# Two adaLN-modulated layers: recurrence and convolution, then attention, each with MLP

A Trainium2 kernel in Tile, and a series of changes to it. Each change is traced through the code, then its result is given.

The kernel keeps eight [128, 512] tiles of `x` in SBUF and runs a first layer of gated recurrence, convolution and MLP, then a second layer of attention and MLP. Weights and activations are split into a high and a low F32R tile, and `mm3` adds three PE products of them into a PSUM bank; ACT makes the high parts and DVE the low parts. `start()` and the attention phase describe their work as `Graph` operations over `Handle` and `Ring` objects, and `Graph.run` calls each operation's function in the order in which it places it. Inside `manual_schedule` the listed engines keep that order, while the framework sets the semaphores and gives a tile its slot at its first write. Some rings of the attention phase are seeded with tiles that earlier code still holds, so that a new tile is placed only after the readers of the one it replaces.

## The inputs

The reference program's inputs, by name, type and shape:

~~~text
x: float32 [1, 512, 1024]
c: float32 [1, 1024]
ada_w: float32 [2, 1024, 6144]
ada_b: float32 [2, 6144]
norm_mix: float32 [2, 1024]
norm_mlp: float32 [2, 1024]
w_in_ab: float32 [1, 1024, 3584]
conv_w: float32 [1, 3, 512]
hg_norm: float32 [1, 512]
lb_logits: float32 [3, 512]
w_out_ab: float32 [1, 1024, 1024]
w_qkv: float32 [1, 1024, 3072]
q_norm: float32 [1, 64]
k_norm: float32 [1, 64]
w_out_c: float32 [1, 1024, 1024]
mlp_w1: float32 [2, 1024, 4096]
mlp_w2: float32 [2, 4096, 1024]
~~~

## The kernel

This version passes the check below. Parts that the changes do not touch are left out, as marked.

~~~python
import heapq
import math
import numpy as np
import concourse.bass as bass
from concourse import mybir
F32 = mybir.dt.float32
F32R = mybir.dt.float32r
PAT = mybir.dt.bfloat16
BF16 = mybir.dt.bfloat16
I32 = mybir.dt.int32
U8 = mybir.dt.uint8
AF = mybir.ActivationFunctionType
ALU = mybir.AluOpType
PSUM = bass.MemoryType.PSUM
P = 128
T = 512
NT = 8
EPS = 1e-6
RK = -1024.0 / 27.0
RN = -2.0
S_NMIX, S_NMLP, S_ADAB, S_CONV, S_HGN, S_LB, S_QN, S_KN, S_END = 0, 16, 32, 128, 140, 144, 156, 157, 158
C_ID, C_O32, C_HS, C_SEL4, C_KEEP = 0, 128, 160, 192, 320
C_SEL, C_LVL, C_END = 320, 832, 1280
ORDER0 = "x0 c x1 x2 r x3 s x4 x5 x6 x7 a0 b0 w0 a1 b1 w1 a2 b2 w2 a3 b3 w3 a4 b4 w4 a5 b5 w5 a6 b6 w6 a7 b7 w7"
CB0 = 8.8
NSQ, NHALF, WARM = 6, 2, ((1.0, 0.213, 19), (8.0, 0.107, 6), (11.0, 0.107, 12))
PARTS = ((0, 1), (2, 3, 4), (5, 6, 7))
STEPS = ((4.5, 7.0, 3.4, 2.5, 2.2, 2.5, 3.5, 2.5, 2.2, 2.5), (3.4, 8.5, 2.8, 2.5, 2.5, 2.8, 2.5, 2.5, 2.5, 2.5))
SHIFT1, SCALE1, GATE1, SHIFT2, SCALE2, GATE2 = range(6)
def constants():
    c = np.zeros((P, C_END), np.float32)
    c[:, C_ID:C_ID + P] = np.eye(P)
    c[:, C_O32:C_O32 + 32] = 1.0 / 128
    for j in range(2):
        c[64 * j:64 * j + 64, C_HS + 16 * j:C_HS + 16 * j + 16] = 1.0 / 64
        c[j:4:2, C_SEL4 + 64 * j:C_SEL4 + 64 * j + 64] = 1.0
    for g in range(4):
        c[32 * g, C_SEL + g * P:C_SEL + g * P + 64] = 1.0
        c[32 * g + 16, C_SEL + g * P + 64:C_SEL + (g + 1) * P] = 1.0
    s = np.arange(P)[:, None]
    t = np.arange(P)[None, :]
    for i in range(7):
        m = 1 << i
        full = (s // (2 * m) == t // (2 * m)) & (s % (2 * m) < m)
        c[:, C_LVL + 64 * i:C_LVL + 64 * (i + 1)] = full[:, np.arange(P) % (2 * m) >= m]
    return c
class Handle:
    def __init__(self, ring=None, t=None):
        self.ring, self.t, self.root, self.birth = ring, t, self, None
        self.writer, self.readers, self.users, self.end = None, [], 0, 0.0
    def parts(self, n=2):
        return [Part(self) for _ in range(n)]
class Part:
    def __init__(self, root):
        self.root, self.writer, self.readers = root, None, []
    @property
    def t(self):
        return self.root.t
class Ring:
    def __init__(self, make, n):
        self.make, self.slots, self.at, self.gate = make, [None] * n, 0, None
    def new(self):
        return Handle(self)
class Op:
    def __init__(self, eng, dur, fn, prio, at, lat):
        self.eng, self.dur, self.fn, self.prio, self.ready, self.lat = eng, dur, fn, prio, at, lat
        self.succ, self.pending, self.handles, self.births, self.placed = [], 0, [], [], False
class Graph:
    LAT, SELF = 0.3, 0.07
    def __init__(self, tol, **free):
        self.ops, self.tol, self.free = [], tol, free
    def op(self, eng, dur, fn, r=(), w=(), prio=1, at=-9.0, lat=None, after=()):
# ... lines 73 to 96 left out
    def wait(self, o, deps):
        for d in dict.fromkeys(deps):
            if d is not o:
                d.succ.append(o)
                o.pending += 1
    def chain(self, ops):
        for a, b in zip(ops, ops[1:]):
            self.wait(b, [a])
# ... lines 105 to 117 left out
    def run(self):
        free, cands, left = self.free, {}, len(self.ops)
        for i, o in enumerate(self.ops):
            o.seq = i
            if not o.pending:
                cands.setdefault(o.eng, []).append(o)
        while left:
            best = None
            for eng, os in cands.items():
                at = [(t, o) for o in os for t in [self.start_of(o, free.get(eng, 0.0))] if t is not None]
                if at:
                    t0 = min(t for t, o in at)
                    t, o = min(((t, o) for t, o in at if t <= t0 + self.tol), key=lambda c: (c[1].prio, c[1].seq))
                    if best is None or t < best[0]:
                        best = t, o
            if best is None:
# ... lines 134 to 136 left out
            for h in o.births:
                r = h.ring
                r.slots[r.at] = h
                h.t = r.make(r.at)
                r.at = (r.at + 1) % len(r.slots)
            o.fn()
            o.placed = True
# ... lines 144 to 147 left out
            for d in o.succ:
                d.ready = max(d.ready, end + (o.lat if d.eng != o.eng else self.SELF if o.eng != "PE" else 0.0))
                d.pending -= 1
                if not d.pending:
                    cands.setdefault(d.eng, []).append(d)
            left -= 1
def act_us(n, psum=False, column=False):
    return 0.094 + n * 0.000833 - 0.042 * psum + 0.093 * column
def dve_us(n):
    return 0.068 + n * 0.00104
def trunk(tc, x_d, c_d, rep_d, small_d, const_d, ada_d, ws_d, win_d, wv_d, woab_d, w1_d, w2_d, wqk_d, wvc_d, woc_d, out_d):
    nc = tc.nc
    act, dve, pool_e, pe, sync = nc.scalar, nc.vector, nc.gpsimd, nc.tensor, nc.sync
    from contextlib import ExitStack
    es = ExitStack()
    def pool(name, space=None, stack=es):
        kw = {} if space is None else {"space": space}
        return stack.enter_context(tc.tile_pool(name=name, bufs=1, reuse_waits="tile", **kw))
    base = pool("base")
    wp = pool("wp")
    x = [base.tile([P, T], F32, name=f"x{i}", tag=f"x{i}") for i in range(NT)]
    small = base.tile([P, S_END], F32, name="small")
    cons = base.tile([P, C_KEEP], F32, name="cons")
    modr = base.tile([P, 96], F32, name="modr")
    modc = base.tile([P, 96], F32, name="modc")
    gsc = base.tile([P, 32], F32, name="gsc")
    lb = base.tile([P, 12], F32, name="lb")
    sel = base.tile([P, 512], F32R, name="sel")
    lvl = base.tile([P, 7 * 64], U8, name="lvl")
    ident = cons[:, C_ID:C_ID + P]
    ones = base.tile([P, P], F32, name="ones")
    o32 = cons[:, C_O32:C_O32 + 32]
    hs = cons[:, C_HS:C_HS + 32]
    sel4 = base.tile([4, P], F32R, name="sel4")
    def halves():
        return (slice(0, 256), slice(256, 512))
    H = halves()
    TN = 2.0
    FULL = slice(0, 512)
    def raw_w(src):
        raw = wp.tile([P, 1024], F32, name="wraw", tag="raw", bufs=3)
        sync.dma_start(raw, src)
        return raw
    def split_w(raw, of=None):
        new = lambda n, tag: of[0].tile([P, 1024], F32R, name=n, tag=tag) if of else wp.tile([P, 1024], F32R, name=n, tag=n, bufs=4)
        hi, lo = [new(n, of and of[1 + i]) for i, n in enumerate(("whi", "wlo"))]
        act.copy(hi, raw)
        dve.tensor_tensor(lo, raw, hi.bitcast(F32), op=ALU.subtract)
        return hi, lo
    def load_w(src, of=None):
        return split_w(raw_w(src), of)
    def mm3(ps, w, wc, h, hs, start, stop):
        whi, wlo = w[0][:, wc], w[1][:, wc]
        pe.matmul(ps, whi, h[0][:, hs], start=start, stop=False)
        pe.matmul(ps, whi, h[1][:, hs], start=False, stop=False)
        pe.matmul(ps, wlo, h[0][:, hs], start=False, stop=stop)
    def ks(k):
        return slice(k * P, (k + 1) * P)
    def split(t_, hi, lo, sl=FULL):
        act.copy(hi[:, sl], t_[:, sl])
        dve.tensor_tensor(lo[:, sl], t_[:, sl], hi[:, sl].bitcast(F32), op=ALU.subtract)
    def rsqrt(ms, m, c, y):
        dve.tensor_scalar(m, ms, EPS, None, op0=ALU.add)
        rsqrt_of(m, c, y)
# ... lines 212 to 221 left out
    LS = 2.0 ** -44
    eps_b = base.tile([P, 1], F32, name="eps_b")
    ls_b = base.tile([P, 1], F32, name="ls_b")
    def rsqrt_act(ms, a, y):
        act.activation(a, ms, AF.Ln, scale=LS, bias=eps_b)
        act.activation(y, a, AF.Exp, scale=-0.5, bias=ls_b)
        rsqrt_step(ms, a, y)
    def rsqrt_step(ms, a, y):
        dve.scalar_tensor_tensor(a, ms, EPS, y, op0=ALU.add, op1=ALU.mult)
        dve.tensor_tensor(a, a, y, op=ALU.mult)
        dve.scalar_tensor_tensor(y, a, -3.0, y, op0=ALU.add, op1=ALU.mult)
    def log_exp_tables():
        tc.keep_in_program_order(act.preload_act_table_set("natural_log_exp_and_others"))
# ... lines 235 to 240 left out
    def acc():
        return mps.tile([P, T], F32, name="acc", tag="acc", bufs=4)
    def lv():
        return mps.tile([P, T], F32, name="lv", tag="lv", bufs=2)
    def misc():
        return mps.tile([P, T], F32, name="misc", tag="misc", bufs=2)
    sacc = [acc() for _ in range(4)] + [lv() for _ in range(2)]
    msp = [misc()[:, :256] for _ in range(2)]
    sacc += [misc() for _ in range(2)]
    cb = adap.tile([P, 1024], F32, name="cb")
    start_s = ExitStack()
    start_s.enter_context(tc.manual_schedule(engines={mybir.EngineType.PE, mybir.EngineType.DVE, mybir.EngineType.Activation,
                                                      mybir.EngineType.SP}))
    dve.memset(eps_b, LS * EPS)
    dve.memset(ls_b, 0.5 * math.log(LS))
    dve.memset(ones, 1.0 / 1024)
    zeros = mp.tile([P, 256], BF16, name="zeros")
    dve.memset(zeros, 0.0)
    log_exp_tables()
    c8 = mp.tile([8, P], F32, name="c8")
    s8 = mp.tile([P, P], F32, name="s8", tag="T256")
    rep8 = mp.tile([P, 1024], F32, name="rep8", tag="Ft")
# ... lines 263 to 265 left out
    mx, ex, rs = lb[:, 8:12], base.tile([P, 12], F32, name="lbe"), lb[:, 4:8]
    gain = adap.tile([P, 32], F32, name="gain")
    adb = adap.tile([P, 96], F32, name="adb")
# ... lines 269 to 275 left out
    def lower_bound():
        dve.tensor_tensor(mx, lg[0], lg[1], op=ALU.max)
        dve.tensor_tensor(mx, mx, lg[2], op=ALU.max)
        for r in range(3):
            dve.tensor_tensor(ex[:, 4 * r:4 * r + 4], lg[r], mx, op=ALU.subtract)
    def lower_bound_end():
        dve.tensor_tensor(rs, ex[:, 0:4], ex[:, 4:8], op=ALU.add)
        dve.tensor_tensor(rs, rs, ex[:, 8:12], op=ALU.add)
        dve.reciprocal(rs, rs)
        dve.tensor_tensor(lb[:, 0:4], ex[:, 0:4], rs, op=ALU.mult)
        dve.tensor_scalar(lb[:, 4:8], lb[:, 0:4], -1.0, 1.0, op0=ALU.mult, op1=ALU.add)
    def late_constants():
        ctmp = wp.tile([P, 1024], F32, name="ctmp", tag="raw", bufs=3)
        act.dma_start(ctmp[:, :C_END - C_SEL], const_d[:, C_SEL:C_END])
        act.copy(sel, ctmp[:, 0:512])
        act.copy(sel4, cons[0:4, C_SEL4:C_SEL4 + P])
        act.copy(lvl, ctmp[:, 512:512 + 7 * 64])
    def ada_dot(l, v, f, raw):
        scr = adap.tile([P, 1024], BF16, name="ascr", tag="ascr", bufs=1)
        col = l * 48 + v * 8 + f
        dve.tensor_tensor_reduce(out=scr, in0=raw, in1=cb, scale=1.0, scalar=0.0, op0=ALU.mult, op1=ALU.add,
                                 accum_out=modr[:, col:col + 1])
    def ada_piece(l, v, f):
        ada_dot(l, v, f, raw_w(ada_d[l, v, f]))
# ... lines 300 to 309 left out
    def mcol(l, v, f):
        c = l * 48 + v * 8 + f
        return modc[:, c:c + 1]
# ... lines 313 to 317 left out
    def background(n):
        for _ in range(min(n, len(todo))):
            l, v, f = todo.pop(0)
            ada_piece(l, v, f)
            if f == 7:
                ada_done(l, v, 0, 8)
    hT = [None] * NT
    def new_h():
        for i in range(NT):
            hT[i] = (base.tile([P, T], F32R, name=f"hh{i}", tag=f"hh{i}"), base.tile([P, T], F32R, name=f"hl{i}", tag=f"hl{i}"))
    def h_tile(i, y, sl, l, which, ysl):
        t_ = base.tile([P, T], F32, name="nt", tag="nt", bufs=2)
# ... lines 330 to 334 left out
    class Norm:
        def __init__(self, l, which, direct):
            self.l, self.which, self.direct = l, which, direct
            self.acc, self.begun, self.sq = None, set(), {}
        def add(self, o, sl):
            hs = [h for h in H if sl.start <= h.start < sl.stop]
            if o not in self.direct and not self.begun.intersection(h.start for h in hs):
                if self.acc is None:
                    self.acc = base.tile([P, T], F32, name="nss", tag="nss")
                self.begun.update(h.start for h in hs)
                act.activation(self.acc[:, sl], x[o][:, sl], AF.Square)
                return
            q = base.tile([P, T], F32, name="nsq", tag="nsq", bufs=2)
            act.activation(q[:, sl], x[o][:, sl], AF.Square)
            if o in self.direct:
                for h in hs:
# ... lines 351 to 353 left out
        def finish(self, ps, hf):
            sl = H[hf]
            parts = [self.acc] + [self.sq[o, sl.start] for o in self.direct]
            for i, q in enumerate(parts):
                pe.matmul(ps, ones, q[:, sl], start=(i == 0), stop=(i == len(parts) - 1))
            a = base.tile([P, 256], F32, name="na", tag="na")
            y = base.tile([P, 256], F32, name="ny", tag="ny", bufs=2)
            rsqrt_act(ps, a, y)
            for i in range(NT):
                h_tile(i, y, sl, self.l, self.which, slice(0, 256))
    def x_add(o, ps, sl, l, v):
        dve.scalar_tensor_tensor(x[o][:, sl], ps, mcol(l, v, o), x[o][:, sl], op0=ALU.mult, op1=ALU.add)
    new_h()
    def start():
        S = Graph(0.1, SP=1.65, ACT=1.9, DVE=0.95)
        H_ = Handle
        def on(eng, us, fn, r=(), w=(), prio=0, **kw):
            return S.op(eng, us, fn, r, w, prio, **kw)
        def on_dve(n, *a, **kw):
            return on("DVE", dve_us(n), *a, **kw)
        def on_act(n, *a, psum=False, column=False, **kw):
            return on("ACT", act_us(n, psum, column), *a, **kw)
        def load(us, tile_, src, h, eng=sync, **kw):
            return on("SP", us, lambda: eng.dma_start(tile_() if callable(tile_) else tile_, src), (), (h,), lat=0.95, **kw)
        hx, hc, hs8, hrep, hsm = [H_() for _ in range(NT)], H_(), H_(), H_(), H_()
        loads = []
        def load_x(i):
            loads.append(load(0.73, x[i], x_d[i], hx[i]))
        raws, whis, wlos = [Ring(lambda k, n=n, dt=dt, b=b: wp.tile([P, 1024], dt, name=n, tag=n, bufs=b), b)
                            for n, dt, b in (("raw", F32, 3), ("whi", F32R, 4), ("wlo", F32R, 4))]
        er = {v: Ring(lambda k, v=v: mp.tile([P, 1024], F32, name="eraw", tag=f"y{2 * k + (v == SHIFT1)}"), 2) for v in (SCALE1, SHIFT1)}
        nts = Ring(lambda k: base.tile([P, T], F32, name="nt", tag="nt", bufs=2), 2)
        ews, ws = {}, {}
        def load_e(v, f):
            h = ews[v, f] = er[v].new()
            loads.append(load(1.46, lambda: h.t, ada_d[0, v, f], h))
        def load_s(f, src=None):
            h = ws[f] = raws.new()
            loads.append(load(1.46, lambda: h.t, ws_d[f] if src is None else src, h))
        for what in ORDER0.split():
            if what == "c":
                loads.append(load(0.05, c8, c_d, hc))
            elif what == "r":
                loads.append(load(0.3, rep8[0:8], rep_d, hrep))
            elif what == "s":
                loads.append(load(0.25, small, small_d, hsm))
            elif what[0] == "x":
                load_x(int(what[1]))
            elif what[0] == "w":
                load_s(int(what[1]))
            else:
                load_e(SCALE1 if what[0] == "a" else SHIFT1, int(what[1]))
        load_s(8, wv_d[0])
        loads.append(load(0.46, cons, const_d[:, :C_KEEP], H_()))
        order = [on("PE", us, lambda: pe.matmul(sacc[5][:, :256], zeros[:, :P], zeros, start=True, stop=True), (), (), 9, at=t0)
                 for t0, us, n in WARM for _ in range(n)]
        on_act(128, lambda: act.activation(s8[0:8], c8, AF.Exp, scale=-1.0), (hc,), (hs8,), -1)
        on("DVE", 1.3, lambda: (dve.tensor_scalar(s8[0:8], s8[0:8], 1.0, None, op0=ALU.add), dve.reciprocal(s8[0:8], s8[0:8]),
                                dve.tensor_tensor(s8[0:8], s8[0:8], c8, op=ALU.mult)), (hc,), (hs8,), -1)
        hcb, hps = H_().parts(), [H_() for _ in range(8)]
        for j in range(2):
            on("PE", 1.3 - 0.45 * j, lambda j=j: [pe.matmul(sacc[j][:, ks(k)], rep8[:, ks(4 * j + k)], s8, start=(k == 0), stop=(k == 3),
                                                  skip_group_check=True) for k in range(4)], (hs8, hrep), (hps[j],))
            if j == 0:
                on_act(T, lambda: act.copy(cb[:, :T], sacc[0]), (hps[0],), (hcb[0],), psum=True, at=CB0)
            else:
                on_dve(T, lambda: dve.tensor_copy(cb[:, T:], sacc[1]), (hps[1],), (hcb[1],))
        hcol = H_()
        on_dve(300, prepare_columns, (hsm,), (hcol,), 3)
        hlb = H_()
        on("DVE", 0.6, lower_bound, (hsm,), (hlb,), 3, at=30.0)
        on("ACT", 0.2, lambda: act.activation(ex, ex, AF.Exp), (), (hlb,), 3)
        on("DVE", 0.8, lower_bound_end, (), (hlb,), 3)
        sqa = base.tile([P, T], F32, name="nss", tag="nss")
        hsq = H_(t=sqa)
        sqs = Ring(lambda k: base.tile([P, T], F32, name="nsq", tag="nsq", bufs=2), 2)
        sq_tags = Ring(lambda k: mp.tile([P, T], F32, name="sqt", tag=f"vt{k}") if k < 4 else
                       mp.tile([P, 2, T], F32, name="sqt", tag=("F2", "Q2", "A", "Kt")[k - 4])[:, 0], 8)
        parts = []
        for i in range(NT):
            if i == 0:
                on_act(T, lambda: act.activation(sqa, x[0], AF.Square), (hx[0],), (hsq,))
            elif i < NSQ:
                q = sq_tags.new()
                on_act(T, lambda i=i, q=q: act.activation(q.t, x[i], AF.Square), (hx[i],), (q,), -1)
                on_dve(T, lambda q=q: dve.tensor_tensor(sqa, sqa, q.t, op=ALU.add), (q, hsq), (hsq,), -1)
            else:
                q = sqs.new()
                on_act(T, lambda i=i, q=q: act.activation(q.t, x[i], AF.Square), (hx[i],), (q,), -1)
                parts.append(q)
        parts.append(hsq)
        hm = [H_() for _ in range(2)]
        for n, q in enumerate(parts):
            for hf, sl in enumerate(H):
                on("PE", 0.43, lambda n=n, q=q, hf=hf, sl=sl: pe.matmul(msp[hf], ones, q.t[:, sl], start=(n == 0),
                                                                          stop=(n == len(parts) - 1)), (q,), (hm[hf],))
        a0 = mp.tile([P, T], F32, name="a0", tag="u0")
        y0 = mp.tile([P, 2, T], F32, name="y0", tag="Qt")[:, 0]
        ha, hy = [H_() for _ in range(2)], [H_() for _ in range(2)]
        for hf, sl in enumerate(H):
            on_act(256, lambda hf=hf, sl=sl: act.activation(a0[:, sl], msp[hf], AF.Ln, scale=LS, bias=eps_b), (hm[hf],), (ha[hf],),
                   psum=True, column=True)
            on_act(256, lambda sl=sl: act.activation(y0[:, sl], a0[:, sl], AF.Exp, scale=-0.5, bias=ls_b), (ha[hf],), (hy[hf],),
                   column=True)
            on_dve(1140, lambda hf=hf, sl=sl: rsqrt_step(msp[hf], a0[:, sl], y0[:, sl]), (hm[hf],), (ha[hf], hy[hf]),
                   hf)
        for k in range(NT):
            hsc, hsh = H_(), H_()
            for v, h in ((SCALE1, hsc), (SHIFT1, hsh)):
                e = ews[v, k]
                on_dve(1024, lambda v=v, e=e, k=k: ada_dot(0, v, k, e.t), (e, *hcb), (h,), 1)
            on_dve(8, lambda k=k: dve.scalar_tensor_tensor(gsc[:, k:k + 1], modr[:, 8 + k:9 + k], adb[:, 8 + k:9 + k], gain[:, k:k + 1],
                                                           op0=ALU.add, op1=ALU.mult), (hcol,), (hsc,), -1)
            on_dve(8, lambda k=k: dve.tensor_tensor(modc[:, k:k + 1], modr[:, k:k + 1], adb[:, k:k + 1], op=ALU.add), (hcol,), (hsh,), -1)
            t_, hh_, hl_ = nts.new(), [H_() for _ in range(2)], [H_() for _ in range(2)]
            tp_ = t_.parts()
            cuts = [(hf, sl, (hf,)) for hf, sl in enumerate(H)] if k < NHALF else [(0, FULL, (0, 1))]
            for hf, sl, fs in cuts:
                n = sl.stop - sl.start
                on_dve(n + 54, lambda k=k, t_=t_, sl=sl: dve.scalar_tensor_tensor(
                    t_.t[:, sl], x[k][:, sl], gsc[:, k:k + 1], y0[:, sl], op0=ALU.mult, op1=ALU.mult),
                    (hx[k], hsc, *[hy[f] for f in fs]), [tp_[f] for f in fs], -1 if k == 0 and hf == 0 else 0)
                on_act(n, lambda k=k, t_=t_, sl=sl: act.activation(hT[k][0][:, sl], t_.t[:, sl], AF.Identity, bias=modc[:, k:k + 1]),
                       (hsh, *[tp_[f] for f in fs]), [hh_[f] for f in fs], 0, column=True)
            on_dve(T + 54, lambda k=k, t_=t_: dve.scalar_tensor_tensor(
                hT[k][1], t_.t, modc[:, k:k + 1], hT[k][0].bitcast(F32), op0=ALU.add, op1=ALU.subtract),
                (hsh, *tp_, *hh_), hl_, 0)
            w = weights_of(S, on_act, on_dve, ws[k], whis.new(), wlos.new())
            for n, (wi, hi_) in enumerate(((0, 0), (1, 0), (0, 1))):
                h = hl_ if hi_ else hh_
                if k == NT - 1:
                    break
                for hf, sl, fs in cuts if not hi_ else [(0, FULL, (0, 1))]:
                    order.append(on("PE", 8 * 0.000417 * (sl.stop - sl.start), lambda k=k, wi=wi, hi_=hi_, sl=sl, w=w: [pe.matmul(
                        sacc[j][:, sl], w[wi].t[:, ks(j)], hT[k][hi_][:, sl], start=(k == 0 and wi == 0 and hi_ == 0 and sl.start == 0),
                        stop=False, skip_group_check=True) for j in range(8)], (w[wi], *[h[f] for f in fs]), hps, 1))
            else:
                continue
            for j in range(8):
                order.append(on("PE", 0.64, lambda k=k, j=j, w=w: [pe.matmul(
                    sacc[j], w[wi].t[:, ks(j)], hT[k][hi_], start=False, stop=(hi_ == 1), skip_group_check=True)
                    for wi, hi_ in ((0, 0), (1, 0), (0, 1))], (*w, *hh_, *hl_), (hps[j],), 1))
        wv0 = weights_of(S, on_act, on_dve, ws[8], whis.new(), wlos.new())
        S.chain(order)
        S.chain(loads)
        S.run()
        return wv0[0].t, wv0[1].t
    def weights_of(S, on_act, on_dve, raw, hi, lo):
        on_act(1024, lambda: act.copy(hi.t, raw.t), (raw,), (hi,), 1)
        on_dve(1024, lambda: dve.tensor_tensor(lo.t, raw.t, hi.t.bitcast(F32), op=ALU.subtract), (raw, hi), (lo,), 1)
        return hi, lo
    wv0 = start()
    start_s.close()
    late_constants()
    order_s = ExitStack()
    order_s.enter_context(tc.manual_schedule(engines={mybir.EngineType.PE}))
    clk, heap, count = [0.0], [], [0]
    def later(delay, fn):
        count[0] += 1
        heapq.heappush(heap, (clk[0] + delay, count[0], fn))
    def run_due(t):
        clk[0] = max(clk[0], t)
        heapq.heappop(heap)[2]()
    def run(gen):
        for dt in gen:
            clk[0] += dt
            while heap and heap[0][0] <= clk[0]:
                run_due(0.0)
    def flush():
        while heap:
            run_due(heap[0][0])
    def steps(gen):
        def go():
            for d in gen:
                later(d, go)
                return
        go()
    Ft = mp.tile([P, 2, T], F32, name="Ft", tag="Ft")
    Qt = mp.tile([P, 2, T], F32, name="Qt", tag="Qt")
    silu = [None] * 4
    def do_hf(ps, F_, j, h):
        act.activation(F_[:, j], ps, AF.Sigmoid)
        dve.tensor_scalar(F_[:, j], F_[:, j], lb[:, 4 + h:5 + h], lb[:, h:h + 1], op0=ALU.mult, op1=ALU.add)
    def do_hg(ps, h):
        silu[h] = mp.tile([P, T], F32, name=f"silu{h}", tag=f"silu{h}")
        act.activation(silu[h], ps, AF.Sigmoid)
        dve.tensor_tensor(silu[h], ps, silu[h], op=ALU.mult)
# ... lines 541 to 544 left out
    F2 = mp.tile([P, 2, T], F32, name="F2", tag="F2")
    Q2 = mp.tile([P, 2, T], F32, name="Q2", tag="Q2")
# ... lines 547 to 550 left out
    vt = [mp.tile([P, T], F32, name=f"vt{t}", tag=f"vt{t}") for t in range(4)]
# ... lines 552 to 569 left out
    def lin(i, use, *args):
        ps = acc()
        w = load_w(win_d[i])
        for k in range(NT):
            mm3(ps, w, ks(k), hT[k], FULL, k == 0, k == NT - 1)
            yield 0.64
        use(ps, *args)
    osb = [None] * 4
    def hgrn_pair(hp, F_, Q_):
        K_ = mp.tile([P, 2, T], F32, name="Kt", tag="Kt")
# ... lines 580 to 583 left out
        A = mp.tile([P, 2, T], F32, name="A", tag="A")
        q01 = [mp.tile([P, 4, 2, 64], F32, name=f"q01{j}", tag=f"A2{j}") for j in range(2)]
        def second(t_, j, m):
            return t_[:, j].rearrange("p (c n two m) -> p c n two m", c=4, two=2, m=m)[:, :, :, 1, :]
        def q01_copy(i):
            for j in range(2):
                act.copy(q01[j][:, :, i].rearrange("p c (n m) -> p c n m", m=1 + i), second(Q_, j, 1 + i))
# ... lines 591 to 634 left out
        for i in range(1, 9):
# ... lines 636 to 642 left out
            if i < 8:
                nt = mp.tile([P, n], F32, name=f"T{n}", tag=f"T{n}")
# ... lines 645 to 653 left out
            if i == 7:
                A2 = [mp.tile([P, 768], F32, name=f"A2{j}", tag=f"A2{j}") for j in range(2)]
# ... lines 656 to 670 left out
        for j in range(2):
# ... lines 672 to 683 left out
            osb[h] = mp.tile([P, T], F32, name=f"osb{h}", tag=f"osb{h}")
# ... lines 685 to 688 left out
    def o_norm():
        yield 2.0
        rows = misc()
        for h in range(4):
            q = base.tile([P, T], F32, name="nsq", tag="nsq", bufs=2)
# ... lines 694 to 697 left out
        mc = mp.tile([P, 2, T], F32, name="mc", tag="Kt")
        e = mp.tile([P, 2, T], F32, name="e", tag="Ft")[:, 0]
        rsqrt(rows, mc[:, 0], mc[:, 1], e)
        ehl = mp.tile([P, 2, T], F32R, name="ehl", tag="Qt")
        split(e, ehl[:, 0], ehl[:, 1])
        yield 12.0
        for h in range(4):
# ... lines 705 to 708 left out
            hgn = base.tile([P, 1], F32, name=f"hgn{h}")
# ... lines 710 to 712 left out
            yh = mp.tile([P, T], F32R, name="ybh", tag=f"vt{h}")
            if h == 0:
                yl01 = mp.tile([P, 2, T], F32R, name="ybl", tag="A")
            yl = yl01[:, h] if h < 2 else mp.tile([P, T], F32R, name="ybl", tag=f"A2{h - 2}")
# ... lines 717 to 725 left out
    def conv(i):
        p3 = []
        for r in range(3):
            yield from lin(4 + 3 * i + r, p3.append)
            background(1)
            if r == 0:
                cv = mp.tile([P, T], F32, name="cv", tag="cv", bufs=2)
                act.copy(cv, p3[0])
            elif r == 1:
                u = mp.tile([P, T + 2], F32, name="u", tag="u")
# ... lines 736 to 742 left out
        yy = mp.tile([P, 2, T], F32R, name="yy", tag=f"y{i}")
# ... lines 744 to 753 left out
    def proj(os, w, sl):
        ps = [acc()[:, :sl.stop - sl.start] for _ in os]
        for part in (order[:4], order[4:]):
            for i, o in enumerate(os):
                for k in part:
                    mm3(ps[i], w[i], ks(k), y[k], sl, k == order[0], k == order[-1])
                    yield 0.00125 * (sl.stop - sl.start)
        for i, o in enumerate(os):
            x_add(o, ps[i], sl, 0, GATE1)
            nrm.add(o, sl)
    HALVED = (4, 5, 6, 7)
    PLACES = {5: (mp, "F2", "Q2"), 6: (mp, "Ft", "Kt")}
    run(proj((0, 1, 2), [load_w(woab_d[o]) for o in (0, 1, 2)], FULL))
    for o in range(3, HALVED[0]):
        run(proj((o,), [load_w(woab_d[o])], FULL))
    ws = {o: load_w(woab_d[o], PLACES.get(o)) for o in HALVED}
    for hf in range(2):
        for o in HALVED:
            run(proj((o,), [ws[o]], H[hf]))
        if hf == 0:
            new_h()
            later(TN, lambda: nrm.finish(misc()[:, :256], 0))
    flush()
    mps_s.close()
# ... lines 778 to 780 left out
    def acc(n=T):
        bank[0] += 1
        b = (bank[0] - 1) % 8
        return pp.tile([P, T], F32, name=f"b{b}", tag=f"b{b}")[:, :n]
    def mlp(l, last, hp, head):
        hid = [None] * 16
        def relu2(j, ps):
            hid[j] = (hp.tile([P, T], F32R, name="hidh", tag=f"hidh{j}"), hp.tile([P, T], F32R, name="hidl", tag=f"hidl{j}"))
            r = hp.tile([P, T], F32, name="relu", tag="relu", bufs=2)
            act.activation(r, ps, AF.Relu)
            s_ = hp.tile([P, T], F32, name="relu2", tag="relu2", bufs=2)
            act.activation(s_, r, AF.Square)
            split(s_, *hid[j])
        nrm = Norm(1, 0, (6, 7)) if not last else None
        for hb in range(2):
            j0 = 0
            if hb == 0:
                hid[:3], j0 = head, 3
            for j in range(j0, 16):
                w = load_w(w1_d[l, hb * 16 + j])
                ps = acc()
                for k in range(NT):
                    mm3(ps, w, ks(k), hT[k], FULL, k == 0, k == NT - 1)
                relu2(j, ps)
                if j > 5:
                    background(2)
            hk = list(hid)
            for o in range(8 if hb == 0 else 5):
                ps = acc()
                for c in range(2):
                    w = load_w(w2_d[l, hb, o, c])
                    for k in range(8):
                        mm3(ps, w, ks(k), hk[c * 8 + k], FULL, c == 0 and k == 0, c == 1 and k == 7)
                x_add(o, ps, FULL, l, GATE2)
                if hb == 1:
                    if last:
                        sync.dma_start(out_d[o], x[o])
                    else:
                        nrm.add(o, FULL)
                if hb == 0:
                    background(3)
        if not last:
            log_exp_tables()
        ps, banks = {}, {}
        for o in range(5, 8):
            w = load_w(w2_d[l, 1, o, 0])
            for hf in range(2):
                banks[bank[0] % 8] = o, hf
                ps[o, hf] = acc(256)
                for k in range(8):
                    mm3(ps[o, hf], w, ks(k), hk[k], H[hf], k == 0, False)
        return nrm, ps, banks, hk[8:], [load_w(w2_d[l, 1, o, 1]) for o in range(5, 8)]
    def mlp_head(l, nin, hp):
        w = [load_w(w1_d[l, j]) for j in range(3)]
        later(TN, lambda: nin.finish(acc(256), 1))
        hid = [(hp.tile([P, T], F32R, name="hidh", tag=f"hidh{j}"), hp.tile([P, T], F32R, name="hidl", tag=f"hidl{j}"))
               for j in range(3)]
        def head(hf):
            ps = [acc(256) for _ in range(3)]
            for k in range(NT):
                for j in range(3):
                    mm3(ps[j], w[j], ks(k), hT[k], H[hf], k == 0, k == NT - 1)
                yield 0.96
            for j in range(3):
                r = hp.tile([P, T], F32, name="relu", tag="relu", bufs=2)
                act.activation(r[:, :256], ps[j], AF.Relu)
                s_ = hp.tile([P, T], F32, name="relu2", tag="relu2", bufs=2)
                act.activation(s_[:, H[hf]], r[:, :256], AF.Square)
                split(s_, *hid[j], H[hf])
        run(head(0))
        flush()
        run(head(1))
        return hid
    m_s = ExitStack()
    hp = pool("mlp0", stack=m_s)
    nin, ps_t, banks, hk_t, w_t = mlp(0, False, hp, mlp_head(0, nrm, hp))
    flush()
    background(100)
    order_s.close()
    order_s.enter_context(tc.manual_schedule(engines={mybir.EngineType.PE, mybir.EngineType.DVE, mybir.EngineType.Activation,
                                                      mybir.EngineType.SP}))
    at_s, ap = ExitStack(), None
    G = Graph(1e-6, SP=-9.0)
    def ring(where, shape, dt, name, n=1):
        return Ring(lambda k: (where() if callable(where) else where).tile(shape, dt, name=name, tag=name, bufs=n), n)
    def bank_ring(bs):
        r = Ring(lambda k: pp.tile([P, T], F32, name=f"b{bs[k]}", tag=f"b{bs[k]}"), len(bs))
        for k, b in enumerate(bs):
            if b in banks:
                r.slots[k] = tail[banks[b]]
        return r
    tail = {k: Handle(t=t_) for k, t_ in ps_t.items()}
    free_b = [b for b in range(8) if b not in banks] + [b for hf in range(2) for b in banks if banks[b][1] == hf]
    miscs, accs, zts = bank_ring(free_b[:2]), bank_ring(free_b[2:4]), bank_ring(free_b[4:])
    raws, whis, wlos = ring(wp, [P, 1024], F32, "raw", 3), ring(wp, [P, 1024], F32R, "whi", 4), ring(wp, [P, 1024], F32R, "wlo", 4)
    w_tail = [(Handle(t=hi), Handle(t=lo)) for hi, lo in w_t]
    whis.slots[1:], wlos.slots[1:] = [w[0] for w in w_tail], [w[1] for w in w_tail]
    nsqs, nts, nys = ring(base, [P, T], F32, "nsq", 2), ring(base, [P, T], F32, "nt", 2), ring(base, [P, 256], F32, "ny", 2)
    nass = ring(base, [P, 256], F32, "na")
    def in_ap(shape, dt, name, n=1):
        r = ring(lambda: ap, shape, dt, name, n)
        ap_rings.append(r)
        return r
    ap_rings = []
    om_t, be_t = [None] * 3, [None] * 3
    def one_tile(ts, i):
        r = Ring(lambda k: ts[i], 1)
        ap_rings.append(r)
        return r
# ... lines 890 to 892 left out
    rows_ = in_ap([P, T], F32, "rows")
    rrs = [in_ap([P, 16], F32, f"r{i}", n) for i, n in enumerate((2, 1, 3, 3))]
    yts = in_ap([P, 16], F32R, "yt", 2)
    xh = {(o, hf): Handle() for o in range(NT) for hf in range(2)}
    new_h()
    def h_parts(tiles):
        ps = [(hi.parts(), lo.parts()) for hi, lo in tiles]
        return [[(hi[hf], lo[hf]) for hi, lo in ps] for hf in range(2)]
    hh = h_parts([[Handle(t=t_) for t_ in hl] for hl in hT])
    def on_act(n, fn, r, w, prio=1, psum=False, column=False, **kw):
        return G.op("ACT", act_us(n, psum, column), fn, r, w, prio, **kw)
    def on_dve(n, fn, r, w, prio=1, **kw):
        return G.op("DVE", dve_us(n), fn, r, w, prio, **kw)
    def on_pe(dur, fn, r, w, prio=0, **kw):
        return G.op("PE", dur, fn, r, w, prio, **kw)
    kg, hkg = base.tile([P, 1], F32, name="kg"), Handle()
    def k_gain():
        dve.tensor_scalar(kg, small[:, S_QN:S_QN + 1], 0.125 / (RK * RK), None, op0=ALU.mult)
        dve.tensor_tensor(kg, kg, small[:, S_KN:S_KN + 1], op=ALU.mult)
    on_dve(100, k_gain, (), (hkg,), 1)
    UNITS = ((1, 0), (2,), (3,))
    def spans_of(i):
        spans, off = [], 0
        for i, b in enumerate(UNITS[i]):
            spans.append((b, off, off + i, P * (b + 1)))
            off += P * (b + 1)
        return spans, off, off + len(spans)
    pats = []
    def open_attention():
# ... lines 922 to 925 left out
        pat, at = ap.tile([P, 2568], PAT, name="pat"), 0
        pool_e.memset(pat, 0.0)
        for i in range(3):
# ... lines 929 to 934 left out
            for ts, name in ((om_t, "om"), (be_t, "be")):
                ts[i] = ap.tile([P, 2 * nw], F32, name=f"{name}{i}")
# ... lines 937 to 945 left out
    def mm3h(ps, cut, w, wc, hs_, hs, start, stop, n, **kw):
        h = hs_[0]
        def fn():
            mm3(cut(ps.t), (w[0].t, w[1].t), wc, (h[0].t, h[1].t), hs, start, stop)
        return on_pe(3 * (n * 0.000417 + 0.002), fn, w + tuple(a for h_ in hs_ for a in h_), (ps,), 1, **kw)
    class NormTasks:
        def __init__(self, direct, acc=None, begun=()):
            self.direct, self.acc, self.sq, self.begun = direct, (acc or ring(base, [P, T], F32, "nss").new()).parts(), {}, set(begun)
        def add(self, o, hf):
# ... lines 955 to 964 left out
            on_act(256, lambda: act.activation(acc.t[:, sl], x[o][:, sl], AF.Square), (xh[o, hf],), (acc,), 0)
    def finish(parts, hf, l, which, table, at=-9.0):
        sl, ps, a, y = H[hf], miscs.new(), nass.new(), nys.new()
        for i, q in enumerate(parts):
            on_pe(0.44, lambda i=i, q=q: pe.matmul(ps.t[:, :256], ones, q.t[:, sl], start=(i == 0), stop=(i == len(parts) - 1)),
                  (q,), (ps,), 0, at=at)
        m = lambda: ps.t[:, :256]
        on_act(256, lambda: act.activation(a.t, m(), AF.Ln, scale=LS, bias=eps_b), (ps,), (a,), 0, psum=True, column=True, after=table)
        on_act(256, lambda: act.activation(y.t, a.t, AF.Exp, scale=-0.5, bias=ls_b), (a,), (y,), 0, column=True)
        on_dve(256, lambda: dve.scalar_tensor_tensor(a.t, m(), EPS, y.t, op0=ALU.add, op1=ALU.mult), (ps, y), (a,), 0)
        on_dve(256, lambda: dve.tensor_tensor(a.t, a.t, y.t, op=ALU.mult), (y, a), (a,), 0)
        on_dve(256, lambda: dve.scalar_tensor_tensor(y.t, a.t, -3.0, y.t, op0=ALU.add, op1=ALU.mult), (a, y), (y,), 0)
        for i in range(NT):
            t_, g, sh = nts.new(), l * 16 + which * 8 + i, mcol(l, SHIFT1 if which == 0 else SHIFT2, i)
            hi, lo = hh[hf][i]
            on_dve(310, lambda i=i, t_=t_, g=g: dve.scalar_tensor_tensor(t_.t[:, sl], x[i][:, sl], gsc[:, g:g + 1], y.t,
                   op0=ALU.mult, op1=ALU.mult), (xh[i, hf], y), (t_,), 0)
            on_act(256, lambda t_=t_, sh=sh, hi=hi: act.activation(hi.t[:, sl], t_.t[:, sl], AF.Identity, bias=sh), (t_,), (hi,), 0,
                   column=True)
            on_dve(310, lambda t_=t_, sh=sh, hi=hi, lo=lo: dve.scalar_tensor_tensor(lo.t[:, sl], t_.t[:, sl], sh,
                   hi.t[:, sl].bitcast(F32), op0=ALU.add, op1=ALU.subtract), (t_, hi), (lo,), 0)
# ... lines 986 to 1017 left out
        def flip():
            for b in bs:
                pe.transpose(col.t[:, 64 * b:64 * b + 64], row.t[64:, ks(b)], ident[64:, 64:])
# ... lines 1021 to 1025 left out
    def qk_norm(p):
# ... lines 1027 to 1034 left out
        def flip():
            for b in range(4):
                pe.transpose(tr.t[0:4, ks(b)], yt.t[:, 4 * b:4 * b + 4].bitcast(F32), ident)
# ... lines 1038 to 1042 left out
        for j in range(2):
            me, other = slice(64 * j, 64 * j + 64), slice(64 - 64 * j, 128 - 64 * j)
            K_ = stks.new()
# ... lines 1046 to 1054 left out
        def logits(j):
            for b, off, _, n in spans:
                zz, kk = z[j].t[:, off:off + max(256, n)], K_[j].t[:, :max(256, n)]
                pe.matmul(zz, Q_[j].t[:, ks(b)], kk, start=(off == 0), stop=False, skip_group_check=True)
                pe.matmul(zz, Q_[j].t[:, ks(4 + b)], kk, start=False, stop=True, skip_group_check=True)
# ... lines 1060 to 1076 left out
            def flip(j=j, tp=tp):
                for b, off, to, n in spans:
                    for c in range(b + 1):
                        o_ = off + P * c
                        w0 = j * nw + to + P * c
                        pe.transpose(tp.t[:, o_:o_ + P], be.t[:, w0:w0 + P], ident)
# ... lines 1083 to 1136 left out
    LATE = (1, 2)
# ... lines 1138 to 1152 left out
    def by_half(hf, n):
        return [(k, s) for k in range(NT) for s in range(n)] if hf == 0 else [(k, s) for s in range(n) for k in range(NT)]
# ... lines 1155 to 1178 left out
    def units(*pairs):
        for p in pairs:
            for i in range(3):
                om, be = unit_z(p, i)
                unit_t(be, i)
                unit_a(be, p, i)
# ... lines 1185 to 1199 left out
    def open_mlp():
        nonlocal h1
        at_s.close()
        h1 = pool("mlp1", stack=m_s1)
    used = [o for o in G.ops if any(h.ring in ap_rings for h in o.handles)]
    gate = G.op("HOST", 0.0, open_mlp, after=used)
    def in_h1(dt, name, n=1):
        r = ring(lambda: h1, [P, T], dt, name, n)
        r.gate = gate
        return r
# ... lines 1210 to 1239 left out
def _tiles(w, kt=8):
    k, m = w.shape
    return np.ascontiguousarray(w.reshape(k // P, P, m // P, P).transpose(2, 1, 0, 3).reshape(m // P, P, k))
def layout(i):
    f = {n: np.asarray(a) for n, a in i.items()}
    A = {}
# ... lines 1246 to 1256 left out
    sm[:, S_QN] = np.tile(f["q_norm"].reshape(64), 2)
    sm[:, S_KN] = np.tile(f["k_norm"].reshape(64), 2)
# ... lines 1259 to 1284 left out
def kernel(**inputs):
# ... lines 1286 to 1288 left out
    A = layout(inputs)
    nc = _bacc.Bacc("TRN2", target_bir_lowering=False, num_devices=1)
    arrays, args = {}, []
    for name, a in A.items():
        arrays[f"in_{name}"] = a
        args.append(nc.dram_tensor(f"in_{name}", a.shape, F32, kind="ExternalInput").ap())
    out = nc.dram_tensor("out_y", (NT, P, T), F32, kind="ExternalOutput").ap()
# ... lines 1296 to 1301 left out
~~~

## The check

Each version is built for the chip and then run in the instruction-level simulator with its race detector on. The run must end, and the outputs must be finite and agree with the reference within bounds. A version can fail by a data race (a PSUM bank conflict among them), a semaphore race, a deadlock, NaN or inf, wrong values, a read of memory that it has not written, or a refusal by the build. The simulator fills memory that was never written with NaN and refuses most reads of bytes that still belong to an earlier tile. Tile gives a tile its slot at its first write; tiles of one tag take their slots in the order in which the code first writes them, while other ready work may be reordered; a deadlock over slots is found when the kernel is built.

## Change 1, to the kernel above

~~~diff
--- before.py
+++ after.py
@@ -151,6 +151,12 @@
                 if not d.pending:
                     cands.setdefault(d.eng, []).append(d)
             left -= 1
+class Joined:
+    def __init__(self, tiles):
+        self.tiles = tiles
+    def __getitem__(self, i):
+        k = i[1].start // T
+        return self.tiles[k][i[0], i[1].start - k * T:i[1].stop - k * T]
 def act_us(n, psum=False, column=False):
     return 0.094 + n * 0.000833 - 0.042 * psum + 0.093 * column
 def dve_us(n):
@@ -829,7 +835,17 @@
                 ps[o, hf] = acc(256)
                 for k in range(8):
                     mm3(ps[o, hf], w, ks(k), hk[k], H[hf], k == 0, False)
-        return nrm, ps, banks, hk[8:], [load_w(w2_d[l, 1, o, 1]) for o in range(5, 8)]
+        ws = []
+        for o in range(5, 8):
+            if last or o == 5:
+                ws.append(load_w(w2_d[l, 1, o, 1]))
+                continue
+            raw, j = raw_w(w2_d[l, 1, o, 1]), 2 * (o - 6)
+            parts = [[hp.tile([P, T], F32R, name=n, tag=f"{n}{j + i}") for i in range(2)] for n in ("hidh", "hidl")]
+            for i in range(2):
+                split(raw[:, i * T:(i + 1) * T], parts[0][i], parts[1][i])
+            ws.append((Joined(parts[0]), Joined(parts[1])))
+        return nrm, ps, banks, hk[8:], ws
     def mlp_head(l, nin, hp):
         w = [load_w(w1_d[l, j]) for j in range(3)]
         later(TN, lambda: nin.finish(acc(256), 1))
@@ -874,7 +890,7 @@
     miscs, accs, zts = bank_ring(free_b[:2]), bank_ring(free_b[2:4]), bank_ring(free_b[4:])
     raws, whis, wlos = ring(wp, [P, 1024], F32, "raw", 3), ring(wp, [P, 1024], F32R, "whi", 4), ring(wp, [P, 1024], F32R, "wlo", 4)
     w_tail = [(Handle(t=hi), Handle(t=lo)) for hi, lo in w_t]
-    whis.slots[1:], wlos.slots[1:] = [w[0] for w in w_tail], [w[1] for w in w_tail]
+    whis.slots[3], wlos.slots[3] = w_tail[0]
     nsqs, nts, nys = ring(base, [P, T], F32, "nsq", 2), ring(base, [P, T], F32, "nt", 2), ring(base, [P, 256], F32, "ny", 2)
     nass = ring(base, [P, 256], F32, "na")
     def in_ap(shape, dt, name, n=1):
~~~

The tail's second-half `w2_d` weights for outputs 6 and 7 are now split into `hidh0`–`hidh3` and `hidl0`–`hidl3` tiles behind a `Joined` wrapper, and one slot each of `whis` and `wlos` is seeded. Two things are to be checked: whether every reader of the old `hidh`/`hidl` tiles precedes their rewrite, and whether `whis.slots[3]` and `wlos.slots[3]` match the slot order of tags `whi` and `wlo`.

In `mlp`, `hk[0]` to `hk[3]` are read by the `mm3` calls for outputs 0 to 4 and by `mm3(ps[o, hf], w, ks(k), hk[k], H[hf], k == 0, False)` for outputs 5 to 7. All of these stand ahead of the new `split` calls, and `hk[8:]` hands on only tiles 8 to 15. Pool `hp` has one slot for each of these tags, so each rewrite waits for those matmuls, and none of them reads a rewritten tile. `Joined` sends columns 0-511 to its first tile and 512-1023 to its second; `ks(k)` is 128 wide and never crosses 512.

Each `load_w` in `mlp` takes one `whi` and one `wlo`. The last four calls are the first-half weights of outputs 5, 6 and 7, then the second-half weights of output 5, and they hold the four slots in that order. `Ring` starts at 0, the oldest. Slots 0 to 2 belong to weights whose matmuls `mlp` has already issued, so leaving them `None` is right. Slot 3 is the pair in `w_tail[0]`, and the fourth new tile waits for exactly that pair.

Verdict: it passes the check.

Result: the version passed the check.

## Change 2, to the kernel above

~~~diff
--- before.py
+++ after.py
@@ -484,9 +484,13 @@
                 if k == NT - 1:
                     break
                 for hf, sl, fs in cuts if not hi_ else [(0, FULL, (0, 1))]:
-                    order.append(on("PE", 8 * 0.000417 * (sl.stop - sl.start), lambda k=k, wi=wi, hi_=hi_, sl=sl, w=w: [pe.matmul(
-                        sacc[j][:, sl], w[wi].t[:, ks(j)], hT[k][hi_][:, sl], start=(k == 0 and wi == 0 and hi_ == 0 and sl.start == 0),
-                        stop=False, skip_group_check=True) for j in range(8)], (w[wi], *[h[f] for f in fs]), hps, 1))
+                    js = [(j, sl) for j in range(8)]
+                    if sl != FULL:
+                        js[7:] = [(7, FULL)] if hf else []
+                    order.append(on("PE", 8 * 0.000417 * (sl.stop - sl.start), lambda k=k, wi=wi, hi_=hi_, js=js, w=w: [pe.matmul(
+                        sacc[j][:, sl], w[wi].t[:, ks(j)], hT[k][hi_][:, sl],
+                        start=(k == 0 and wi == 0 and hi_ == 0 and sl.start == 0), stop=False, skip_group_check=True)
+                        for j, sl in js], (w[wi], *[h[f] for f in (range(hf + 1) if k < NHALF and not hi_ else fs)]), [hps[j] for j, _ in js], 1))
             else:
                 continue
             for j in range(8):
~~~

In the half-width passes of `start()`, `sacc[7]` is left out of the first half and gets one full-width matmul in the second. Two things are to be checked: whether the full-width matmul on `sacc[7]` waits for both halves of `hT[k][0]`, and whether each `sacc` bank gets exactly one `start=True`, ahead of all its other accumulating matmuls.

For `k` below `NHALF`, ACT writes `hh_[0]` and `hh_[1]` in separate operations. In the second half `js` ends with `(7, FULL)` and the read list is `range(hf + 1)`, which names both. An operation becomes a candidate only when `pending` is zero, so the full-width matmul is issued after both writes. For the `hi_` pass and for larger `k`, `sl` is `FULL`, all eight banks stay in `js`, and `fs` is `(0, 1)`.

`S.chain(order)` fixes the sequence, with the closed `WARM` groups first. At `k`, `wi` and `hi_` all 0, the first-half operation has `sl.start` 0 and starts `sacc[0]` to `sacc[6]`. In the second, the comprehension's own `sl` starts at 256 for those seven and at 0 for `(7, FULL)`, so `sacc[7]` gets its one start with its first matmul. By the Trainium skill's page "PSUM — Partial Sum Buffer", a start clears the bits of the whole 2 KiB bank, so columns 256-511 of the other seven are overwritten once and added to afterwards. Every later term has `start` false.

Verdict: it passes the check.

Result: the version passed the check.

## Change 3, on top of change 2

This one passes the check and is taken as given; a later change starts from it.

~~~diff
--- before.py
+++ after.py
@@ -21,9 +21,9 @@
 S_NMIX, S_NMLP, S_ADAB, S_CONV, S_HGN, S_LB, S_QN, S_KN, S_END = 0, 16, 32, 128, 140, 144, 156, 157, 158
 C_ID, C_O32, C_HS, C_SEL4, C_KEEP = 0, 128, 160, 192, 320
 C_SEL, C_LVL, C_END = 320, 832, 1280
-ORDER0 = "x0 c x1 x2 r x3 s x4 x5 x6 x7 a0 b0 w0 a1 b1 w1 a2 b2 w2 a3 b3 w3 a4 b4 w4 a5 b5 w5 a6 b6 w6 a7 b7 w7"
-CB0 = 8.8
-NSQ, NHALF, WARM = 6, 2, ((1.0, 0.213, 19), (8.0, 0.107, 6), (11.0, 0.107, 12))
+ORDER0 = "c x0 x1 r x2 x3 x4 x5 x6 x7 s a0 b0 w0 X0 X1 X2 X3 X4 X5 X6 X7 a1 b1 w1 a2 b2 w2 a3 b3 w3 a4 b4 w4 a5 b5 w5 a6 b6 w6 a7 b7 w7"
+CB0 = 0.0
+NSQ, NHALF, WARM = 7, 1, ((1.0, 0.213, 19), (8.0, 0.107, 6), (11.0, 0.107, 12))
 PARTS = ((0, 1), (2, 3, 4), (5, 6, 7))
 STEPS = ((4.5, 7.0, 3.4, 2.5, 2.2, 2.5, 3.5, 2.5, 2.2, 2.5), (3.4, 8.5, 2.8, 2.5, 2.5, 2.8, 2.5, 2.5, 2.5, 2.5))
 SHIFT1, SCALE1, GATE1, SHIFT2, SCALE2, GATE2 = range(6)
@@ -245,7 +245,8 @@
     def misc():
         return mps.tile([P, T], F32, name="misc", tag="misc", bufs=2)
     sacc = [acc() for _ in range(4)] + [lv() for _ in range(2)]
-    msp = [misc()[:, :256] for _ in range(2)]
+    msp = misc()
+    msp = [msp[:, :256], msp[:, 256:]]
     sacc += [misc() for _ in range(2)]
     cb = adap.tile([P, 1024], F32, name="cb")
     start_s = ExitStack()
@@ -375,10 +376,10 @@
             return on("ACT", act_us(n, psum, column), *a, **kw)
         def load(us, tile_, src, h, eng=sync, **kw):
             return on("SP", us, lambda: eng.dma_start(tile_() if callable(tile_) else tile_, src), (), (h,), lat=0.95, **kw)
-        hx, hc, hs8, hrep, hsm = [H_() for _ in range(NT)], H_(), H_(), H_(), H_()
+        hx, hc, hs8, hrep, hsm = [H_().parts() for _ in range(NT)], H_(), H_(), H_(), H_()
         loads = []
-        def load_x(i):
-            loads.append(load(0.73, x[i], x_d[i], hx[i]))
+        def load_x(i, hf):
+            loads.append(load(0.46, x[i][:, H[hf]], x_d[i][:, H[hf]], hx[i][hf]))
         raws, whis, wlos = [Ring(lambda k, n=n, dt=dt, b=b: wp.tile([P, 1024], dt, name=n, tag=n, bufs=b), b)
                             for n, dt, b in (("raw", F32, 3), ("whi", F32R, 4), ("wlo", F32R, 4))]
         er = {v: Ring(lambda k, v=v: mp.tile([P, 1024], F32, name="eraw", tag=f"y{2 * k + (v == SHIFT1)}"), 2) for v in (SCALE1, SHIFT1)}
@@ -397,8 +398,8 @@
                 loads.append(load(0.3, rep8[0:8], rep_d, hrep))
             elif what == "s":
                 loads.append(load(0.25, small, small_d, hsm))
-            elif what[0] == "x":
-                load_x(int(what[1]))
+            elif what[0] in "xX":
+                load_x(int(what[1]), int(what[0] == "X"))
             elif what[0] == "w":
                 load_s(int(what[1]))
             else:
@@ -425,28 +426,30 @@
         on("ACT", 0.2, lambda: act.activation(ex, ex, AF.Exp), (), (hlb,), 3)
         on("DVE", 0.8, lower_bound_end, (), (hlb,), 3)
         sqa = base.tile([P, T], F32, name="nss", tag="nss")
-        hsq = H_(t=sqa)
+        hsq = H_(t=sqa).parts()
         sqs = Ring(lambda k: base.tile([P, T], F32, name="nsq", tag="nsq", bufs=2), 2)
         sq_tags = Ring(lambda k: mp.tile([P, T], F32, name="sqt", tag=f"vt{k}") if k < 4 else
                        mp.tile([P, 2, T], F32, name="sqt", tag=("F2", "Q2", "A", "Kt")[k - 4])[:, 0], 8)
-        parts = []
-        for i in range(NT):
-            if i == 0:
-                on_act(T, lambda: act.activation(sqa, x[0], AF.Square), (hx[0],), (hsq,))
-            elif i < NSQ:
-                q = sq_tags.new()
-                on_act(T, lambda i=i, q=q: act.activation(q.t, x[i], AF.Square), (hx[i],), (q,), -1)
-                on_dve(T, lambda q=q: dve.tensor_tensor(sqa, sqa, q.t, op=ALU.add), (q, hsq), (hsq,), -1)
-            else:
-                q = sqs.new()
-                on_act(T, lambda i=i, q=q: act.activation(q.t, x[i], AF.Square), (hx[i],), (q,), -1)
-                parts.append(q)
-        parts.append(hsq)
+        qs = [None] + [sq_tags.new() if i < NSQ else sqs.new() for i in range(1, NT)]
         hm = [H_() for _ in range(2)]
-        for n, q in enumerate(parts):
-            for hf, sl in enumerate(H):
+        for hf, sl in enumerate(H):
+            parts = []
+            for i in range(NT):
+                if i == 0:
+                    on_act(256, lambda sl=sl: act.activation(sqa[:, sl], x[0][:, sl], AF.Square), (hx[0][hf],), (hsq[hf],), hf)
+                    continue
+                if hf == 0:
+                    qs[i] = (qs[i], qs[i].parts())
+                q, qp = qs[i]
+                on_act(256, lambda i=i, q=q, sl=sl: act.activation(q.t[:, sl], x[i][:, sl], AF.Square), (hx[i][hf],), (qp[hf],), -1 + hf)
+                if i < NSQ:
+                    on_dve(256, lambda q=q, sl=sl: dve.tensor_tensor(sqa[:, sl], sqa[:, sl], q.t[:, sl], op=ALU.add), (qp[hf], hsq[hf]), (hsq[hf],), -1 + hf)
+                else:
+                    parts.append((q, qp[hf]))
+            parts.append((Handle(t=sqa), hsq[hf]))
+            for n, (q, h) in enumerate(parts):
                 on("PE", 0.43, lambda n=n, q=q, hf=hf, sl=sl: pe.matmul(msp[hf], ones, q.t[:, sl], start=(n == 0),
-                                                                          stop=(n == len(parts) - 1)), (q,), (hm[hf],))
+                                                                      stop=(n == len(parts) - 1)), (h,), (hm[hf],))
         a0 = mp.tile([P, T], F32, name="a0", tag="u0")
         y0 = mp.tile([P, 2, T], F32, name="y0", tag="Qt")[:, 0]
         ha, hy = [H_() for _ in range(2)], [H_() for _ in range(2)]
@@ -472,7 +475,7 @@
                 n = sl.stop - sl.start
                 on_dve(n + 54, lambda k=k, t_=t_, sl=sl: dve.scalar_tensor_tensor(
                     t_.t[:, sl], x[k][:, sl], gsc[:, k:k + 1], y0[:, sl], op0=ALU.mult, op1=ALU.mult),
-                    (hx[k], hsc, *[hy[f] for f in fs]), [tp_[f] for f in fs], -1 if k == 0 and hf == 0 else 0)
+                    (*[hx[k][f] for f in fs], hsc, *[hy[f] for f in fs]), [tp_[f] for f in fs], -1 if k == 0 and hf == 0 else 0)
                 on_act(n, lambda k=k, t_=t_, sl=sl: act.activation(hT[k][0][:, sl], t_.t[:, sl], AF.Identity, bias=modc[:, k:k + 1]),
                        (hsh, *[tp_[f] for f in fs]), [hh_[f] for f in fs], 0, column=True)
             on_dve(T + 54, lambda k=k, t_=t_: dve.scalar_tensor_tensor(
@@ -795,7 +798,7 @@
             s_ = hp.tile([P, T], F32, name="relu2", tag="relu2", bufs=2)
             act.activation(s_, r, AF.Square)
             split(s_, *hid[j])
-        nrm = Norm(1, 0, (6, 7)) if not last else None
+        nrm = Norm(1, 0, (5, 6, 7)) if not last else None
         for hb in range(2):
             j0 = 0
             if hb == 0:
~~~

## Change 4, on top of change 1

~~~diff
--- before.py
+++ after.py
@@ -890,7 +890,7 @@
     miscs, accs, zts = bank_ring(free_b[:2]), bank_ring(free_b[2:4]), bank_ring(free_b[4:])
     raws, whis, wlos = ring(wp, [P, 1024], F32, "raw", 3), ring(wp, [P, 1024], F32R, "whi", 4), ring(wp, [P, 1024], F32R, "wlo", 4)
     w_tail = [(Handle(t=hi), Handle(t=lo)) for hi, lo in w_t]
-    whis.slots[3], wlos.slots[3] = w_tail[0]
+    whis.slots[1:], wlos.slots[1:] = [w[0] for w in w_tail], [w[1] for w in w_tail]
     nsqs, nts, nys = ring(base, [P, T], F32, "nsq", 2), ring(base, [P, T], F32, "nt", 2), ring(base, [P, 256], F32, "ny", 2)
     nass = ring(base, [P, 256], F32, "na")
     def in_ap(shape, dt, name, n=1):
~~~

It seeds slots 1 to 3 of `whis` and `wlos` with all three `w_tail` pairs, two of which are `Joined` tiles in `hidh`/`hidl`, in place of slot 3 alone. Two things are to be checked: whether each new `whi` or `wlo` tile is placed after the last reader of the slot it takes, and whether the added waits on `w_tail` handles close no cycle.

The last four `load_w` calls of `mlp` are the first-half weights of outputs 5, 6 and 7 and the second-half weights of output 5, so those four hold the slots of `whi` and `wlo`. The pairs for outputs 6 and 7 are `Joined` and hold none. The rings now read `None`, `w_tail[0]`, `w_tail[1]`, `w_tail[2]`. The first three new tiles need the slots of first-half weights, whose matmuls `mlp` has already issued. The fourth needs the slot of `w_tail[0]`. Since `r.at` steps 0, 1, 2, 3, the fourth is placed after the second, and the second waits in ring slot 1 for `w_tail[0]` itself. No new tile is placed ahead of the reader that frees its slot.

The seeded handles delay the second, third and fourth new tiles until the products on `w_tail` are placed. A product made by `mm3h` waits for its weight pair, its hidden pair and its accumulator. For `w_tail` these come out of `mlp` as `w_t`, `hk_t` and `ps_t`, none of them a new `whi` or `wlo` tile. The added waits run one way and close no circle; the kernel above seeds its rings by the same line.

Verdict: it passes the check.

Result: the version passed the check.

## Change 5, to the kernel above

~~~diff
--- before.py
+++ after.py
@@ -21,9 +21,9 @@
 S_NMIX, S_NMLP, S_ADAB, S_CONV, S_HGN, S_LB, S_QN, S_KN, S_END = 0, 16, 32, 128, 140, 144, 156, 157, 158
 C_ID, C_O32, C_HS, C_SEL4, C_KEEP = 0, 128, 160, 192, 320
 C_SEL, C_LVL, C_END = 320, 832, 1280
-ORDER0 = "x0 c x1 x2 r x3 s x4 x5 x6 x7 a0 b0 w0 a1 b1 w1 a2 b2 w2 a3 b3 w3 a4 b4 w4 a5 b5 w5 a6 b6 w6 a7 b7 w7"
-CB0 = 8.8
-NSQ, NHALF, WARM = 6, 2, ((1.0, 0.213, 19), (8.0, 0.107, 6), (11.0, 0.107, 12))
+ORDER0 = "c x0 x1 r x2 x3 x4 x5 x6 x7 s a0 b0 w0 X0 X1 X2 X3 X4 X5 X6 X7 a1 b1 w1 a2 b2 w2 a3 b3 w3 a4 b4 w4 a5 b5 w5 a6 b6 w6 a7 b7 w7"
+CB0 = 0.0
+NSQ, NHALF, WARM = 7, 1, ((1.0, 0.213, 19), (8.0, 0.107, 6), (11.0, 0.107, 12))
 PARTS = ((0, 1), (2, 3, 4), (5, 6, 7))
 STEPS = ((4.5, 7.0, 3.4, 2.5, 2.2, 2.5, 3.5, 2.5, 2.2, 2.5), (3.4, 8.5, 2.8, 2.5, 2.5, 2.8, 2.5, 2.5, 2.5, 2.5))
 SHIFT1, SCALE1, GATE1, SHIFT2, SCALE2, GATE2 = range(6)
~~~

It reorders `ORDER0`, adds the tokens `X0` to `X7`, and sets `CB0` to 0.0, `NSQ` to 7 and `NHALF` to 1. Two things are to be checked: whether the branches over `ORDER0` give each `X` token a load whose `ews` entry holds the right data, and whether `er[SHIFT1]` can reuse its two slots for every handle, including any without a reader.

The branch `elif what[0] == "x"` takes lower case only, so `X0` to `X7` reach the final `else`. Their first letter is not `a`, so each calls `load_e(SHIFT1, int(what[1]))`, a load of `ada_d[0, SHIFT1, f]`. `b0` and then `X0` set `ews[SHIFT1, 0]`; `X1` to `X7` and then `b1` to `b7` set the rest. Both loads for an `f` carry the same piece, so whichever handle stays in `ews` gives `ada_dot` the right data. The full loads of `x` come from `x0` to `x7`.

`er[SHIFT1]` gets sixteen handles, `b0`, `X0` to `X7`, `b1` to `b7`, alternately in tags `y1` and `y3`. `b0` and `X1` to `X7` are named by their load alone, so the next load into that slot waits, beyond its place in the chain, only for that DMA. `X0` is read by `ada_dot`, and `X2` takes its slot. That `ada_dot` needs `X0` and `hcb`, which comes from loads `c` and `r`, all ahead of `X2` in the chain. From `b3` on, each load of this ring waits for the `ada_dot` of the handle two back, which again needs only that load and `hcb`. Every slot is freed.

Verdict: it passes the check.

Result: the version passed the check.

## Change 6, on top of change 3

~~~diff
--- before.py
+++ after.py
@@ -245,8 +245,7 @@
     def misc():
         return mps.tile([P, T], F32, name="misc", tag="misc", bufs=2)
     sacc = [acc() for _ in range(4)] + [lv() for _ in range(2)]
-    msp = misc()
-    msp = [msp[:, :256], msp[:, 256:]]
+    msp = [misc()[:, :256] for _ in range(2)]
     sacc += [misc() for _ in range(2)]
     cb = adap.tile([P, 1024], F32, name="cb")
     start_s = ExitStack()
~~~

It gives the two `msp` halves a `misc` tile each again, in place of two column ranges of one tile. Two things are to be checked: whether the first writes of `msp[0]`, `msp[1]`, `sacc[6]` and `sacc[7]` come in an order that two `misc` slots can serve, and whether each `sacc` write into a reused slot follows the last read of its `msp` half.

PE writes `msp[0]` from the first-half squares and `msp[1]` from the second-half ones. `sacc[6]` is first written by the first-half operation of `k` = 0, which reads `hh_[0]`. `sacc[7]` is first written by the second-half operation through `(7, FULL)`, which reads `hh_[0]` and `hh_[1]`. `hh_[f]` is made from half `f` of `y0`, and that half is finished by `rsqrt_step(msp[f], ...)`. If `msp[1]` comes before `sacc[6]`, the two `msp` tiles hold both slots and `sacc[6]` takes that of `msp[0]`. If it comes after, `sacc[6]` and `msp[1]` take the empty slot and that of `msp[0]`, whose readers are done by then. Either way `sacc[7]` takes the slot of `msp[1]`, and no more than two tiles are live.

The readers of `msp[f]` are the `AF.Ln` activation and then the first instruction of `rsqrt_step`. Both lie on the path to `hh_[f]`, so `sacc[6]` follows the last read of `msp[0]` and `sacc[7]` that of `msp[1]`. `Graph.run` places each operation after those it depends on, and these readers rest on the `ones` matmuls of their own half, which need no `sacc` result, so PE's wait for a slot always ends.

Verdict: it passes the check.

Result: the version passed the check.
